# A change to a kernel

A Trainium2 kernel in raw Bass. Each change is traced through the code before it is run; then its result is given, and at the end why.

## The inputs

From the reference program:

~~~python
D_MODEL = 1024
BATCH = 1
SEQ = 512
DEPTH = 2
GRID_W = 64
CTX_LEN = 256
N_MIXERS = 2
GLA_HEADS = 4
GLA_DK = D_MODEL // 2
GLA_DV = D_MODEL
GLA_DK_HEAD = GLA_DK // GLA_HEADS
GLA_DV_HEAD = GLA_DV // GLA_HEADS
GLA_LOW_RANK = 16
GLA_GATE_NORM = 16.0
GLA_CHUNK = 64
ROPE_BASE = 10000.0
NA_HEADS = 16
NA_HEAD_DIM = D_MODEL // NA_HEADS
NA_KH = 8
NA_KW = 16
D_FF = 2816
CONV_W = 3
EPS = 1e-6
MLA_HEADS = 8
QK_NOPE_DIM = 64
QK_ROPE_DIM = 32
QK_HEAD_DIM = QK_NOPE_DIM + QK_ROPE_DIM
V_HEAD_DIM = 64
Q_LORA_RANK = 384
KV_LORA_RANK = 256
ROPE_THETA = 10000.0
Q_BLOCK = 128
RWKV_HEAD_DIM = 64
RWKV_HEADS = 4
RWKV_WIDTH = RWKV_HEADS * RWKV_HEAD_DIM
DECAY_LORA = 64
AAA_LORA = 64
GATE_LORA = 128
MV_LORA = 32
GN_EPS = 64e-5
CONV_WIDTH = 256
CONV_K = 3
D_FF_2 = 4 * D_MODEL
N_BRANCH = 3
NORM_EPS = 1e-6
GATE_COLS = N_BRANCH * D_MODEL
MLA_COLS = Q_LORA_RANK + KV_LORA_RANK + QK_ROPE_DIM
RWKV_COLS = 3 * RWKV_WIDTH + DECAY_LORA + AAA_LORA + GATE_LORA
def setup_inputs(seed=0):
    out = dict(first_inputs(seed))
    for name, value in second_inputs(seed + 1).items():
        if name != "x":
            out[name + "_2"] = value
    return out
def setup_inputs(seed=0):
    import zlib
    import numpy as np
    out = dict(_drawn_inputs(seed))
    spreads = {}
    factors = {'norm1_g': 4.235,
     'norm2_g': 4.04,
     'ffn_conv_b': 6.329,
     'gla_a_b': 3.822,
     'gla_norm_g': 7.955,
     'na_rpb': 8.0,
     'mla_q_a_norm_2': 8.0,
     'mla_kv_a_norm_2': 6.423,
     'mla_q_norm_2': 8.0,
     'mla_k_norm_2': 8.0,
     'rwkv_w2_2': 5.763,
     'rwkv_a0_2': 4.202,
     'rwkv_k_k_2': 2.858,
     'rwkv_k_a_2': 2.706,
     'rwkv_ln_w_2': 3.156,
     'rwkv_ln_b_2': 8.0,
     'rwkv_v_mu_2': 3.514,
     'rwkv_v0_2': 7.405}
    for name, (base, spread) in spreads.items():
        noise = np.random.default_rng([zlib.crc32(name.encode()), seed]).standard_normal(out[name].shape)
        drawn = base * np.exp(spread * noise) if base else spread * noise
        out[name] = __import__('jax').numpy.asarray(drawn.astype(out[name].dtype))
    for name, factor in factors.items():
        out[name] = (out[name] * factor).astype(out[name].dtype)
    return out
~~~

## The kernel

This version passes the check below. Parts that the changes do not touch are left out, as marked.

~~~python
import itertools
import numpy as np
import concourse.bass as bass
import concourse.mybir as mybir
F32 = mybir.dt.float32
I32 = mybir.dt.int32
FR = mybir.dt.float32r
ALU = mybir.AluOpType
ACT = mybir.ActivationFunctionType
AX = mybir.AxisListType
D = 1024
TL, TC = 512, 256
TA = TL + TC
NEG = -1e30
HG = 4
CH = 128
# ... lines 17 to 28 left out
    at, out = 0, {}
# ... lines 30 to 37 left out
    at, out = 0, {}
# ... lines 39 to 42 left out
def bc(ap, axis, n):
    dims = [list(x) for x in ap.ap]
    dims.insert(axis, [0, n])
    return bass.AP(ap.tensor, ap.offset, dims)
# ... lines 47 to 51 left out
        self.sem, self.count, self.end, self.slot, self.bank, self.maker = {}, {}, {}, {}, {}, {}
    def at(self, *key):
        if not key or key[0] is None:
            return None, 0
        if not self.sem:
            return None, 0
        return self.sem[key[0]], self.count[key]
    def ended(self, stage, engine):
        if not self.sem or (stage, engine) not in self.end:
# ... lines 61 to 64 left out
    def then_inc(self, sem, by):
        return self
# ... lines 67 to 70 left out
    def up(self, name, *key):
        by = 16 if self.name == "sp" else 1
        assert self.ev.maker.setdefault(name, self.name) == self.name, name
        n = self.n[name] = self.n.get(name, 0) + by
        if key or name not in self.ev.count:
            if self.ev.sem:
                assert n <= self.ev.count[(name,) + key], (name, key)
            else:
                self.ev.count[(name,) + key] = n
        if self.name != "sp":
            self.own = (name, n)
        return self.ev.sem.get(name), by
    def wait_ge(self, sem, n):
        if sem is None or n <= self.seen.get(sem.name, 0):
            return
        self.seen[sem.name] = n
        if self.eng is not None:
            self.eng.wait_ge(sem, n)
# ... lines 89 to 97 left out
    def mm(self, o, l, r, start, stop):
        return self.eng.matmul(o, lhsT=l, rhs=r, start=start, stop=stop) if self.eng else Nothing()
# ... lines 100 to 103 left out
    def f(self, o, i, func, bias=0.0, scale=1.0, total=None):
        self.behind()
        return self.eng.activation(o, i, func, bias=bias, scale=scale, accum_out=total) if self.eng else Nothing()
    def tt(self, o, a, b, op):
        self.behind()
        return self.eng.tensor_tensor(o, a, b, op) if self.eng else Nothing()
# ... lines 110 to 146 left out
    for _ in gen:
# ... lines 148 to 150 left out
        self.ev, self.PS, self.ids, self.size, self.freed, self.i = ev, PS, ids, size, freed, 0
    def take(self, *key):
        b = self.ids[self.i % len(self.ids)]
        self.i += 1
        self.ev.bank[key] = (b, self.size)
        before = []
        for j in range(b, b + self.size):
            if self.freed.get(j) not in before:
                before.append(self.freed.get(j))
            self.freed[j] = key
        return self.PS[:, 512 * b:512 * (b + self.size)], [x for x in before if x]
def program(nc, T, out, ctx):
    ev = Events()
    at = ev.at
# ... lines 165 to 179 left out
    NBt = ctx.enter_context(nc.sbuf_tensor("NBt", [128, 2 * TA + 2 * TL], F32))
# ... lines 181 to 196 left out
    PS = ctx.enter_context(nc.psum_tensor("PS", [128, 8 * 512], F32))
# ... lines 198 to 211 left out
        o, _ = VS[name]
# ... lines 213 to 224 left out
    def psum(*key):
        b, size = ev.bank.get(key, (0, 1))
        return PS[:, 512 * b:512 * (b + size)]
# ... lines 228 to 230 left out
        before = turn["used"].get(i)
# ... lines 232 to 250 left out
    def raw(key, n):
# ... lines 252 to 308 left out
    def emptied(pe, before):
        for x in before:
            pe.wait_ge(*at(*x))
# ... lines 312 to 496 left out
    L_COST, C_COST = [0.0] + [0.5] * 8, [0.2, 0.2, 1.4, 0.0, 1.4, 0.0]
# ... lines 498 to 516 left out
    def gla_steps():
        got = list(L_COST)
        for k in range(len(g_items)):
            lv = L_COST if k + 1 < len(g_items) else []
# ... lines 521 to 552 left out
        for _ in levels(0):
# ... lines 554 to 584 left out
        for _ in range(n):
# ... lines 586 to 628 left out
    def gla_pe(pe):
        rg = banks(range(8))
# ... lines 631 to 695 left out
        def back(h):
# ... lines 697 to 705 left out
            for n, c in enumerate(back_order):
                cs = slice(c * CH, c * CH + CH)
# ... lines 708 to 746 left out
        def levels(k):
# ... lines 748 to 750 left out
            for l in range(LEV + 2):
                if 1 <= l <= 2:
# ... lines 753 to 759 left out
                    for g in range(4):
                        rows, ts_ = slice(32 * g, 32 * g + 32), slice(256 * seg + 128 * x + 32 * g, 256 * seg + 128 * x + 32 * g + 32)
# ... lines 762 to 785 left out
        def chunks(k):
# ... lines 787 to 795 left out
            def values(x):
                c = 2 * seg + x
                cs = slice(c * CH, c * CH + CH)
# ... lines 799 to 855 left out
        for part, _ in enumerate(gla_run(levels, chunks, inputs, qk, v, gates, ready, back, finish, mods)):
            cur["rg"] = (banks([4, 5]), banks(range(8)))[part]
        pe.end("gla")
    def gla_act(act):
# ... lines 860 to 950 left out
        def back(h):
            yield from idles(2)
            for n, c in enumerate(back_order):
                yield
                if n:
                    cs = slice(c * CH, c * CH + CH)
# ... lines 957 to 1018 left out
    def gla_dve(dve):
# ... lines 1020 to 1051 left out
        def gates(h):
# ... lines 1053 to 1060 left out
            for d in (1, 0):
                lst = CH - 1 if d == 0 else 0
                f = (lambda a: a) if d == 0 else rev
                for c in range(6):
                    cs = slice(c * CH, c * CH + CH)
# ... lines 1066 to 1145 left out
        def chunks(k):
# ... lines 1147 to 1159 left out
            def outputs(x):
                c = 2 * seg + x
                cs = slice(c * CH, c * CH + CH)
# ... lines 1163 to 1331 left out
        st, segs, rg, split = f"f{i}", ffn_segs(i), banks(range(8)), ffn_split(i)
# ... lines 1333 to 1502 left out
        for _ in range(3):
# ... lines 1504 to 1516 left out
    def na_pe(pe):
        rg = banks(range(8))
# ... lines 1519 to 1527 left out
        def product(tl, name, full, wh, wl, t0, tn, per, between=None):
# ... lines 1529 to 1564 left out
        def scores(it):
# ... lines 1566 to 1572 left out
            for c, k0 in ((0, TC + NKEY[m]), (256, 0)):
                for hf in range(2):
                    rows = slice(64 * hf, 64 * hf + 64)
# ... lines 1576 to 1696 left out
    def na_pool(pool):
        pool.after("f0")
        def split_pool(p, tl):
# ... lines 1700 to 1702 left out
            for c in range(0, n, 512):
                cs = slice(c, c + 512)
                pool.tt(lo[:, cs], raw(("na" + p, tl), n)[:, cs], hi[:, cs].bitcast(F32), ALU.subtract).then_inc(
# ... lines 1706 to 1719 left out
        rg = banks(range(4, 8))
# ... lines 1721 to 1730 left out
    def final_dve(dve):
# ... lines 1732 to 1740 left out
        for j, x in enumerate((r_sum, q_sum)):
            dve.tt(chunked(x, 4), bc(ident, 1, 4), bc((r, q)[j], 2, 128), ALU.mult).then_inc(*dve.up("final", "fin_d", j))
# ... lines 1743 to 1768 left out
    def halve_act(act, n, *key):
        o = ev.slot.get(key, 0) * SLOT + 1024
        act.wait_ge(*loaded(*key))
        act.f(ringr[:, o:o + n], raw(key, n), ACT.Copy).then_inc(*act.up("t_hi", *key))
# ... lines 1773 to 1815 left out
    sa.at = a_at
# ... lines 1817 to 1919 left out
    def merge_dve(dve, l, gate, first, early=0, behind=0):
        for _ in range(behind):
            yield
        for n in range(8):
# ... lines 1924 to 1929 left out
            dve.tt(MG[n] if first else YB[:, 1, :], psum("mo", l, gate, n), YB[:, 0, :], ALU.mult).then_inc(*dve.up("mo", l, gate, n))
# ... lines 1931 to 1941 left out
    def mla_pe(pe, l):
        rg = banks(range(8))
        outs = []
        for j, tiles in ((0, (0, 1, 2)), (1, (0, 1, 2)), (0, (3,)), (1, (3,)), (2, M_ORDER)):
# ... lines 1946 to 1953 left out
            def part(k, t, low):
# ... lines 1955 to 1958 left out
                for g, cs in enumerate(cols):
                    o = outs[2 * t + g][:, 0:cs.stop - cs.start]
                    i = pe.mm(o, x, wh[:, k - k0, cs], k == 0 and not low, k == 7 and low)
                    if not low:
                        pe.mm(o, x, wl[:, k - k0, cs], False, False)
# ... lines 1964 to 1985 left out
        def front():
# ... lines 1987 to 1997 left out
            for t in range(4):
                ts_ = slice(128 * t, 128 * t + 128)
# ... lines 2000 to 2059 left out
            def take(self, *key):
                return cur["side"].take(*key)
# ... lines 2062 to 2081 left out
    def m_in_act(act, l, j):
        act.wait_ge(*loaded("m_in", l, j))
        act.wait_ge(*(at(*last_up(0)) if l else at("pr_full", "f1", j_value(1), 1, 0)))
        act.f(m_hi_at(l, j), raw(("m_in", l, j), 672 * M_CUT[j][1]), ACT.Copy).then_inc(*act.up("t_hi", "m_in", l, j))
    def m_in_pool(pool, l, j):
# ... lines 2087 to 2089 left out
        w = raw(("m_in", l, j), 672 * nk).rearrange("p (k c) -> p k c", k=nk)
# ... lines 2091 to 2093 left out
    def mla_act(act, l):
# ... lines 2095 to 2103 left out
        def front():
# ... lines 2105 to 2122 left out
            for t in range(4):
# ... lines 2124 to 2131 left out
                act.f(MV[:, t, :, :], kv[:, :, 1, :], ACT.Copy).then_inc(*act.up("mla_made", "mv", l, t))
# ... lines 2133 to 2154 left out
        def side():
            for j in range(6):
# ... lines 2157 to 2161 left out
                act.f(CC[j], psum("cv_c", l, j), ACT.Copy).then_inc(*act.up("cv_c", l, j))
# ... lines 2163 to 2168 left out
    def rope_tables(dve):
# ... lines 2170 to 2172 left out
        dve.tt(a.rearrange("p (c j) -> p c j", c=4), bc(rt_[3][:, 0:4], 2, 16), bc(freq, 1, 4), ALU.mult).then_inc(*dve.up("rt"))
# ... lines 2174 to 2189 left out
    def rope_gains(dve, l):
        dve.wait_ge(*at("mla_made", "rt_a", 1))
        for w in range(2):
            g = rgain[l][w]
            for half in range(2):
                a, b = slice(16 * half, 16 * half + 16), slice(16 - 16 * half, 32 - 16 * half)
                dve.tt(ropes[w][0][:, :, a], cosb, bc(g[:, a], 1, 4), ALU.mult).then_inc(*dve.up("rt"))
                dve.stt(ropes[w][1][:, :, a], sinb, 1.0 if half else -1.0, bc(g[:, b], 1, 4), ALU.mult, ALU.mult).then_inc(*dve.up("rt"))
    def swapped(x):
        return bass.AP(x.tensor, x.offset + 16, [list(d) for d in x.ap[:-1]] + [[-16, 2], [1, 16]])
    def mla_dve(dve, l):
# ... lines 2201 to 2203 left out
        def front():
# ... lines 2205 to 2219 left out
            for g in range(2):
                dve.tt(cdg[:, g, :, :], bc(ident, 1, 4), bc(ss8[:, 4 * g:4 * g + 4], 2, 128), ALU.mult).then_inc(*dve.up("mla_in", "cd", l, g))
            yield 10
            yield 5
            for t in range(4):
# ... lines 2225 to 2233 left out
                dve.tt(QKN[0][:, t, :, :].rearrange("p (b h) e -> p b h e", b=2), half_heads(psum("mla_in", "qn", l, t)).rearrange("p b (h e) -> p b h e", h=4),
                       bc(b4(r16[:, t, 0:8]), 3, 96), ALU.mult).then_inc(*dve.up("mla_in", "qn", l, t))
                kv = psum("mla_in", "kn", l, t).rearrange("p (h w e) -> p h w e", h=8, w=2)
                dve.tt(QKN[1][:, t, :, 0:64], kv[:, :, 0, :], bc(r16[:, t, 8:16], 2, 64), ALU.mult).then_inc(*dve.up("mla_in", "kn", l, t))
                dve.tt(QKN[1][:, t, :, 64:96], bc(kr[:, 32 * t:32 * t + 32], 1, 8), bc(r16[:, t, 8:16], 2, 32), ALU.mult).then_inc(*dve.up("mla_in", "rope"))
                x, q3 = QKN[0][:, t, :, 64:96], qrt.rearrange("p (h e) -> p h e", h=8)
                q4 = qrt.rearrange("p (h a j) -> p h a j", h=8, a=2)
                dve.tt(q4, swapped(x), bc(ropes[0][1][:, t, :].rearrange("p (a j) -> p a j", a=2), 1, 8), ALU.mult).then_inc(*dve.up("mla_in", "rope"))
                dve.tt(x, x, bc(ropes[0][0][:, t, :], 1, 8), ALU.mult).then_inc(*dve.up("mla_in", "rope"))
# ... lines 2243 to 2257 left out
        def spread(it):
# ... lines 2259 to 2263 left out
            dve.tt(mdg[z], bc(ident, 1, 2), bc(mst[z][:, 4:6], 2, 128), ALU.mult).then_inc(*dve.up("m_dg", l, it))
# ... lines 2265 to 2319 left out
    ra.at = s_base + 8 * TL
    C = ra(8 * 513).rearrange("p (k t) -> p k t", k=8)
    mx = ra(8 * TL).rearrange("p (k t) -> p k t", k=8)
    a_, g_ = (ra(2 * TL).rearrange("p (k t) -> p k t", k=2) for _ in range(2))
    sk = ra(2048)
    s_, kk = (sk[:, o:o + 1024].rearrange("p (k t) -> p k t", k=2) for o in (0, 1024))
    rtm = [ra(TL), ra(TL)]
# ... lines 2327 to 2331 left out
    rr, rk, rv = mx[:, 0:2, :], mx[:, 2:4, :], mx[:, 4:6, :]
# ... lines 2333 to 2336 left out
    AR = AR0.rearrange("p (k c w t) -> p k c w t", k=2, c=4, w=2)
    v4 = lambda z, n: z[:, n, :].rearrange("p (c t) -> p c t", c=4)
    vt, bt, ktk = (ra(1024).rearrange("p (c f) -> p c f", c=4) for _ in range(3))
    rm1, rml, rmlt = NBt[:, 2 * TA:2 * TA + TL], NBt[:, 2 * TA + TL:2 * TA + 2 * TL], ra(512)
# ... lines 2341 to 2346 left out
    MLb = w4(mx[:, 4:8, :].rearrange("p k t -> p (k t)"))
    LL, LT = w4(sk), w4(lt)
# ... lines 2349 to 2354 left out
    h2_ = lambda z: z[:, 0:256].rearrange("p (h t) -> p h t", h=2)
    rcol = lambda ap, hd: ap[:, (hd % 2) * 128:(hd % 2) * 128 + 128]
    rrow = lambda hd: slice(64 * (hd % 2), 64 * (hd % 2) + 64)
# ... lines 2358 to 2362 left out
    def rw_sp(sp, l):
# ... lines 2364 to 2372 left out
        o_, _ = CS["cmf"]
# ... lines 2374 to 2376 left out
        const(sp, "rw_m", rm1).then_inc(*sp.up("ld_masks"))
        const(sp, "rw_l", rml).then_inc(*sp.up("ld_masks"))
        const(sp, "rw_lt", rmlt).then_inc(*sp.up("ld_masks", l))
        for j in range(3, 8):
            tile(j)
        if l:
            stream(sp, ("rv1",), ("rw_in_full", "xv_full"), [(T["rw_v1"], 0, 8, 0, 32)])
        for n in range(8):
            merge_sp(sp, l, 0, T["mla_w_o"][l], 4, n)
    def rw_pe(pe, l):
        rg = banks(range(8))
        for n in range(8):
# ... lines 2389 to 2391 left out
            if n == 5:
                for i in range(2):
# ... lines 2394 to 2397 left out
                    pe.mm(o, bd64, rtm[i], True, True).then_inc(*pe.up("rw_in_full", "kn_full", l, i))
        if l:
            o, before = rg.take("rw_made", "xv")
            emptied(pe, before)
            tile_last(tile_pe(pe, l, o[0:32, :], 256, ("rv1",), False)).then_inc(*pe.up("rw_in_full", "xv_full"))
        def chain():
# ... lines 2404 to 2407 left out
            for j in range(3):
                for n in range(2):
                    cs = slice(n * 128, n * 128 + 128)
                    w, x = ((rw2[0:64, cs], mx[0:64, 6, :]), (ra2[64:128, cs], mx[64:128, 6, :]), (rg2[:, cs], mx[:, 7, :]))[j]
                    o, before = rg.take("rw_made", "wag", l, n, j)
                    emptied(pe, before)
                    pe.mm(o, w, x, True, True).then_inc(*pe.up("rw_in_full", "wag_full", l, n, j))
            yield
            if l:
                for n in range(2):
# ... lines 2418 to 2421 left out
                    pe.mm(o, rv2[0:32, n * 128:n * 128 + 128], dif[1][0:32, :], True, True).then_inc(*pe.up("rw_in_full", "vs_full", n))
            yield
            for j, src in enumerate((rv, a_, rk)):
# ... lines 2425 to 2428 left out
                for n in range(2):
# ... lines 2430 to 2433 left out
                    t.then_inc(*pe.up("rw_in_full", "tr_full", l, j, n))
# ... lines 2435 to 2437 left out
            for n in range(2):
                o, before = rg.take("rw_in", "bon", l, n)
                emptied(pe, before)
                pe.wait_ge(*at("rw_in", "rkb", l, n))
                pe.mm(o, bd64, rtm[n], True, True).then_inc(*pe.up("rw_in_full", "bon_full", l, n))
            yield
        def loop(n):
# ... lines 2445 to 2475 stand in the diff
                        o, before = rg.take("rw_copied", "N_a", l, n, c, step)
                        emptied(pe, before)
                        for hd in hds:
                            t = pe.mm(rcol(o, hd), nt[:, hd, :], nn[:, hd, :], True, True)
                        t.then_inc(*pe.up("rw_power_full", "N_full", l, n, c, step))
                    if step < 2:
                        o, before = rg.take("rw_power", "Nt_v", l, n, c, step)
                        emptied(pe, before)
                        for hd in hds:
                            t = pe.mm(rcol(o, hd), nn[:, hd, :], nt[:, hd, :], True, True)
                        t.then_inc(*pe.up("rw_power_full", "Nt_full", l, n, c, step))
                    if step:
                        o, before = rg.take("rw_power", "Y_v", l, n, c, step)
                        emptied(pe, before)
# ... lines 2490 to 2495 stand in the diff
                pe.wait_ge(*at("rw_power", "Y_v", l, n, c, 3))
                o, before = rg.take("rw_copied", "X0", l, n, c)
                emptied(pe, before)
# ... lines 2499 to 2505 stand in the diff
                    if c:
                        pe.mm(o, AR[rrow(hd), n, c, 0, :], M[rrow(hd), n, :], True, False)
                    pe.mm(o, MLb[:, hd, 2, :], vt[:, c, hs], c == 0, True).then_inc(*pe.up("rw_inverse_full", "Rs_full", l, c, hd))
                yield
                yield
# ... lines 2511 to 2516 stand in the diff
                    emptied(pe, before)
                    for hd in hds:
                        t = pe.mm(rcol(o, hd), LL[:, hd, lv, :], Y[:, hd, :], True, True)
                    t.then_inc(*pe.up("rw_inverse_full", "Wb_full", l, n, c, lv))
                    if lv < 3:
                        o, before = rg.take("rw_copied", "Wt", l, n, c, lv)
                        emptied(pe, before)
# ... lines 2524 to 2529 stand in the diff
                    o, before = rg.take("rw_inverse", "Yl", l, n, c, lv)
                    emptied(pe, before)
                    for hd in hds:
                        t = pe.mm(rcol(o, hd), Xm[:, hd, :], Wb[:, hd, :], True, True)
                    t.then_inc(*pe.up("rw_inverse_full", "Yl_full", l, n, c, lv))
                    if lv < 3:
                        pe.wait_ge(*at("rw_copied", "Wt", l, n, c, lv))
                        o, before = rg.take("rw_inverse", "Xl", l, n, c, lv)
                        emptied(pe, before)
                        for hd in hds:
                            t = pe.mm(rcol(o, hd), Y[:, hd, :], Wt[:, hd, :], True, True)
                        t.then_inc(*pe.up("rw_inverse_full", "Xl_full", l, n, c, lv))
# ... lines 2542 to 2544 left out
                o, before = rg.take("rw_copied", "U", l, n, c)
                emptied(pe, before)
                for hd in hds:
                    t = pe.mm(o[:, (hd % 2) * 64:(hd % 2) * 64 + 64], Y[:, hd, :], Rs[:, hd * 64:hd * 64 + 64], True, True)
                t.then_inc(*pe.up("rw_out_full", "U_full", l, n, c))
                yield
                yield
                pe.wait_ge(*at("rw_copied", "U", l, n, c))
                if c < 3:
                    o, before = rg.take("st_M", l, n, c)
                    emptied(pe, before)
                    for hd in hds:
                        hs = slice(hd * 64, hd * 64 + 64)
                        pe.mm(o[rrow(hd), 0:64], bt[:, c, hs], U[:, hs], True, False)
                        t = pe.mm(o[rrow(hd), 0:64], ktk[:, c, hs], vt[:, c, hs], False, True)
                    t.then_inc(*pe.up("rw_out_full", "M_full", l, n, c))
                o, before = rg.take("rw_copied", "yT", l, n, c)
                emptied(pe, before)
                for hd in hds:
                    o2, hs = o[rrow(hd), 0:128], slice(hd * 64, hd * 64 + 64)
                    if c:
                        pe.mm(o2, M[rrow(hd), n, :], AR[rrow(hd), n, c, 1, :], True, False)
                    pe.mm(o2, U[:, hs], MLb[:, hd, 1, :], c == 0, False)
                    t = pe.mm(o2, vt[:, c, hs], MLb[:, hd, 3, :], False, True)
                t.then_inc(*pe.up("rw_out_full", "yT_full", l, n, c))
# ... lines 2570 to 2572 left out
        rg = turn["rg8"] = banks(range(8))
        for n in range(2):
            o, before = rg.take("rw_normed", "ym", l, n)
            emptied(pe, before)
            pe.wait_ge(*at("rw_copied", "yT", l, n, 3))
            pe.mm(o, bd64, yT[:, n, :], True, True).then_inc(*pe.up("rw_in_full", "ym_full", l, n))
        o, before = rg.take("rw_normed", "yv", l, 0)
        emptied(pe, before)
        for n in range(2):
            pe.wait_ge(*at("rw_made", "y_sq", l, n))
            for c in range(4):
                t = pe.mm(o[:, 8 * n + 2 * c:8 * n + 2 * c + 2], rtm[n][:, 128 * c:128 * c + 128], bd64[:, 0:128:64], True, True)
        t.then_inc(*pe.up("rw_in_full", "yv_full", l))
    def spread_pe(pe, rg, l):
        pe.wait_ge(*at("rw_made", "yv_rs", l))
        for n in range(2):
            o, before = rg.take("rw_normed", "yw", l, n)
            emptied(pe, before)
            for c in range(4):
                for hd in range(2):
                    x = 8 * n + 2 * c + hd
                    t = pe.mm(o[rrow(hd), 128 * c:128 * c + 128], y_r[:, x:x + 1].broadcast_to([128, 64]), ident, True, True)
            t.then_inc(*pe.up("rw_in_full", "yw_full", l, n))
    def rw_act(act, l):
        halve_act(act, 1024, "rw", l, 0)
        act.after(f"m{l}")
        for n in range(8):
            halve_act(act, *((1024, "rw", l, n + 1) if n < 7 else (256, "rv1") if l else (1024, "mg", l, 0, 0)))
            act.wait_ge(*at("rw_full", l, n))
            act.f(C[:, n, 1:513], psum("rw_made", "r_c", l, n), ACT.Copy).then_inc(*act.up("rw_made", "r_c", l, n))
            for i in range(2):
                if n == 4:
                    act.wait_ge(*at("rw_in", "kk", l, i))
                    act.f(rtm[i], kk[:, i, :], ACT.Square).then_inc(*act.up("rw_made", "kk_sq", l, i))
                elif n == 6:
                    act.wait_ge(*at("rw_in", "kn_r", l, i))
                    act.f(rtm[i], rtm[i], ACT.Sqrt).then_inc(*act.up("rw_made", "kn_rs", l, i))
        if l:
            halve_act(act, 1024, "mg", l, 0, 0)
            act.wait_ge(*at("rw_in_full", "xv_full"))
            act.f(xv[0:32, 1:513], psum("rw_made", "xv")[0:32, :], ACT.Copy).then_inc(*act.up("rw_made", "xv"))
        def chain():
# ... lines 2615 to 2618 left out
            for j in range(3):
                for n in range(2):
                    act.wait_ge(*at("rw_in_full", "wag_full", l, n, j))
                    o = psum("rw_made", "wag", l, n, j)
                    if j < 2:
                        act.f((s_, a_)[j][:, n, :], o, ACT.Sigmoid, bias=V(f"{('w0', 'a0')[j]}{l}", n)).then_inc(*act.up("rw_made", "wag", l, n, j))
                    else:
                        act.f(g_[:, n, :], o, ACT.Copy).then_inc(*act.up("rw_made", "wag", l, n, j))
            yield
            if l:
                for n in range(2):
                    act.wait_ge(*at("rw_in_full", "vs_full", n))
                    act.f(rtm[n], psum("rw_made", "vs", n), ACT.Sigmoid, bias=V("v0", n)).then_inc(*act.up("rw_made", "vs", n))
# ... lines 2632 to 2640 left out
            for j, dst in enumerate((vt, bt, ktk)):
                for n in range(2):
                    act.wait_ge(*at("rw_in_full", "tr_full", l, j, n))
                    act.f(dst[:, :, n * 128:n * 128 + 128], psum("rw_made", "tr_in", l, j, n).rearrange("p (c f) -> p c f", c=4),
                          ACT.Copy).then_inc(*act.up("rw_made", "tr_in", l, j, n))
                if j == 0:
                    yield
                    yield
# ... lines 2649 to 2662 stand in the diff
                        act.wait_ge(*at("rw_power_full", "N_full", l, n, c, step))
                        if step == 1:
                            act.wait_ge(*at("rw_power_full", "Y_full", l, n, c, step))
                        act.wait_ge(*at("rw_power_full", "Nt_full", l, n, c, min(step, 1)))
                        if step:
                            act.wait_ge(*at("rw_power_full", "Y_full", l, n, c, step))
                        act.f(N[:, hp, :], h2_(psum("rw_copied", "N_a", l, n, c, step)), ACT.Copy).then_inc(*act.up("rw_copied", "N_a", l, n, c, step))
                    yield
                yield
                act.wait_ge(*at("rw_inverse_full", "X0_full", l, n, c))
                act.f(Xm[:, hp, :], h2_(psum("rw_copied", "X0", l, n, c)), ACT.Copy).then_inc(*act.up("rw_copied", "X0", l, n, c))
                yield
                for lv in range(1, 4):
                    yield
# ... lines 2677 to 2682 stand in the diff
                yield
                act.wait_ge(*at("rw_out_full", "U_full", l, n, c))
                act.f(U[:, n * 128:n * 128 + 128], psum("rw_copied", "U", l, n, c)[:, 0:128], ACT.Copy).then_inc(*act.up("rw_copied", "U", l, n, c))
                yield
                yield
                cs = slice(c * 128, c * 128 + 128)
                act.wait_ge(*at("rw_out_full", "yT_full", l, n, c))
                act.f(yT[:, n, cs], psum("rw_copied", "yT", l, n, c)[:, 0:128], ACT.Copy).then_inc(*act.up("rw_copied", "yT", l, n, c))
                yield
        rw_turns(chain(), loop, merge_act(act, l, 0))
        for n in range(2):
            act.wait_ge(*at("rw_normed", "ym", l, n))
            act.f(rtm[n], yT[:, n, :], ACT.Square, scale=1 / 8).then_inc(*act.up("rw_made", "y_sq", l, n))
    def rw_dve(dve, l):
        dve.after(f"m{l}")
        dve.memset(C[:, :, 0:1], 0.0).then_inc(*dve.up("rw_in", "r_c0"))
        for n in range(8):
# ... lines 2700 to 2702 left out
            for i in range(2):
                if n == 3:
                    dve.ts(kk[:, i, :], rk[:, i, :], V(f"k_k{l}", i), None, ALU.mult, None).then_inc(*dve.up("rw_in", "kk", l, i))
                elif n == 5:
                    dve.wait_ge(*at("rw_in_full", "kn_full", l, i))
                    dve.ts(rtm[i], psum("rw_in", "kn", l, i), 1e-24, None, ALU.max, None).then_inc(*dve.up("rw_in", "kn", l, i))
                    dve.recip(rtm[i], rtm[i]).then_inc(*dve.up("rw_in", "kn_r", l, i))
        for n in range(2):
            dve.wait_ge(*at("rw_made", "kn_rs", l, n))
            dve.tt(kk[:, n, :], kk[:, n, :], rtm[n], ALU.mult).then_inc(*dve.up("rw_in", "ka_"))
        dve.ts(omk, V(f"k_a{l}", 0, 2), -1.0, 1.0, ALU.mult, ALU.add).then_inc(*dve.up("rw_in", "omk"))
        def chain():
# ... lines 2715 to 2724 left out
            for n in range(2):
# ... lines 2726 to 2729 left out
                dve.stt(d4, bc(c4[:, :, 127], 2, 128), -0.5, c4, ALU.mult, ALU.add).then_inc(*dve.up("rw_in", "Dm", l, n))
            yield
            if l:
                for n in range(2):
                    dve.wait_ge(*at("rw_made", "vs", n))
                    dve.tt(dif[0], vfirst[:, n * TL:n * TL + TL], rv[:, n, :], ALU.subtract).then_inc(*dve.up("rw_in", "vf"))
                    dve.tt(dif[0], dif[0], rtm[n], ALU.mult).then_inc(*dve.up("rw_in", "vf"))
                    dve.tt(rv[:, n, :], rv[:, n, :], dif[0], ALU.add).then_inc(*(dve.up("rw_in", "rv", l) if n else dve.up("rw_in", "vf")))
            for n in range(2):
                dve.wait_ge(*at("rw_made", "wag", l, n, 1))
                dve.ts(dif[n], a_[:, n, :], V(f"k_a{l}", n), omk[:, n:n + 1], ALU.mult, ALU.add).then_inc(*dve.up("rw_in", "ka_"))
                dve.tt(rk[:, n, :], rk[:, n, :], dif[n], ALU.mult).then_inc(*dve.up("rw_in", "ka_"))
                dve.tt(a_[:, n, :], a_[:, n, :], kk[:, n, :], ALU.mult).then_inc(*dve.up("rw_in", "ka_"))
            for n in range(2):
                dve.stt(rtm[n], rr[:, n, :], V(f"r_k{l}", n), rk[:, n, :], ALU.mult, ALU.mult).then_inc(*dve.up("rw_in", "rkb", l, n))
# ... lines 2745 to 2747 left out
            for n in range(2):
                dve.stt(AR[:, n, :, 0, :], v4(kk, n), -1.0, EC[:, n, :, 0:128], ALU.mult, ALU.mult).then_inc(*dve.up("rw_in", "c_ar_"))
                dve.tt(AR[:, n, :, 1, :], v4(rr, n), EC[:, n, :, 1:129], ALU.mult).then_inc(*dve.up("rw_in", "c_ar_"))
                dve.tt(a_[:, n, :], a_[:, n, :], EN[:, n, :], ALU.mult).then_inc(*dve.up("rw_in", "c_ar_"))
                dve.tt(rk[:, n, :], rk[:, n, :], EN[:, n, :], ALU.mult).then_inc(*(dve.up("rw_in", "c_ar", l) if n else dve.up("rw_in", "c_ar")))
            for n in range(2):
                dve.wait_ge(*at("rw_in_full", "bon_full", l, n))
                dve.tt(bon[:, n, :], psum("rw_in", "bon", l, n), rv[:, n, :], ALU.mult).then_inc(*dve.up("rw_in", "bon", l, n))
            yield
# ... lines 2757 to 2778 stand in the diff
                        dve.wait_ge(*at("rw_power_full", "Nt_full", l, n, c, step))
                        if step:
                            dve.wait_ge(*at("rw_power_full", "Y_full", l, n, c, step))
                        dve.cp(Nt[:, hp, :], h2_(psum("rw_power", "Nt_v", l, n, c, step))).then_inc(*dve.up("rw_power", "Nt_v", l, n, c, step))
# ... lines 2783 to 2788 stand in the diff
                    dve.wait_ge(*at("rw_inverse_full", "Rs_full", l, c, hd))
                    dve.cp(Rs[:, hd * 64:hd * 64 + 64], psum("rw_inverse", "Rs", l, c, hd)[:, 0:64]).then_inc(*dve.up("rw_inverse", "Rs", l, c, hd))
                yield
                for lv in range(1, 4):
# ... lines 2793 to 2798 stand in the diff
                    if lv < 3:
                        dve.wait_ge(*at("rw_inverse_full", "Xl_full", l, n, c, lv))
# ... lines 2801 to 2806 stand in the diff
                if n and c == 3:
                    for z in range(2):
                        dve.wait_ge(*at("rw_inverse_full", "Wt_full", l, z, 3, 2))
                    turn["q_split"] = q_split(l)
                    turn["q_split"].dve(dve, 1)
                yield
                if c < 3:
                    src = psum("st_M", l, n, c)[:, 0:64]
                    dve.wait_ge(*at("rw_out_full", "M_full", l, n, c))
                    dve.wait_ge(*at("rw_out_full", "yT_full", l, n, c))
                    if c:
                        dve.tt(M[:, n, :], src, M[:, n, :], ALU.add).then_inc(*dve.up("st_M"))
                        src = M[:, n, :]
                    dve.ts(M[:, n, :], src, wm[:, n, c:c + 1], wm[:, n, c + 1:c + 2], ALU.mult, ALU.mult).then_inc(*dve.up("st_M", l, n, c))
                yield
        rw_turns(chain(), loop, merge_dve(dve, l, 0, False, behind=3))
        for n in range(2):
            dve.wait_ge(*at("rw_in_full", "ym_full", l, n))
            dve.stt(yT[:, n, :], psum("rw_normed", "ym", l, n), -1 / 64, yT[:, n, :], ALU.mult, ALU.add).then_inc(*dve.up("rw_normed", "ym", l, n))
    def rw_pool(pool, l):
        for n in range(8):
            halve_pool(pool, 1024, "rw", l, n)
        if l:
            halve_pool(pool, 256, "rv1")
        halve_pool(pool, 1024, "mg", l, 0, 0)
        def chain():
# ... lines 2833 to 2839 stand in the diff
    mh, ml = (t8(z) for z in GF)
    sg, tp = [scr[:, z * TL:z * TL + TL] for z in (0, 1)], [scr[:, z * TL:z * TL + TL] for z in (2, 3)]
    row = acc[:, 0:TL]
    upt = [scr[:, 24 * TL + z * TL:25 * TL + z * TL] for z in range(2)]
    ms_at = lambda k, t0, tn: (MF[0][:, k * TL:k * TL + TL], MF[0][:, (8 + k) * TL:(9 + k) * TL])
    mg_at = lambda k, t0, tn: (MF[1][:, k * TL:k * TL + TL], MF[1][:, (8 + k) * TL:(9 + k) * TL])
# ... lines 2846 to 2872 left out
    def tail_pe(pe, l):
        rg, split = turn["rg8"], q_split(l)
        for j, (what, q, n) in enumerate(q_groups()):
            first = what == "up" and q == 0 and n == 0
# ... lines 2877 to 2880 left out
            products(pe, rg, split, j, 8, (LOW,), src, ready, lambda t, s: (f"q{l}", j, t, s), q_freed(l, what, q, n),
                     (lambda: rstd_pe(pe, rg, f"p{l}", (LAT,), ("ss_p",))) if first else (lambda: spread_pe(pe, rg, l)) if j == 0 else None)
            if first:
# ... lines 2884 to 2897 left out
    def tail_act(act, l):
# ... lines 2899 to 2901 left out
        for j, (what, q, n) in enumerate(q_groups()):
# ... lines 2903 to 2908 left out
            for t in range(2):
                k = 2 * n + t
                if what == "gate":
# ... lines 2912 to 2917 left out
                    act.f(mh[:, k, :], MG[k], ACT.Copy).then_inc(*act.up("merge_made", "q_mh", l, k))
                elif what == "merge" or what == "down" and q == 3 and l == 0:
# ... lines 2920 to 2926 left out
                elif what == "up":
# ... lines 2928 to 2931 left out
                    act.f(mg_at(k, 0, TL)[0], upt[t], ACT.Copy).then_inc(*act.up("mlp_made", "q_hi", l, q, k))
        act.end(f"s{l}")
    def tail_dve(dve, l):
        split = turn["q_split"]
        dve.wait_ge(*at("rw_in_full", "yv_full", l))
# ... lines 2937 to 2939 left out
        for n in range(2):
            dve.wait_ge(*at("rw_in_full", "yw_full", l, n))
# ... lines 2942 to 2944 left out
        for j, (what, q, n) in enumerate(q_groups()):
# ... lines 2946 to 2951 left out
            for t in range(2):
# ... lines 2953 to 2961 left out
                elif what == "up":
# ... lines 2963 to 2967 left out
            for k in (2 * n, 2 * n + 1):
# ... lines 2969 to 2972 left out
                elif what == "up":
# ... lines 2974 to 3080 left out
def constants():
    CS, NC = const_spec()
    c = np.zeros((128, NC), np.float32)
    def put(name, a, rows=slice(0, 128)):
        o, n = CS[name]
        c[rows, o:o + n] = a
# ... lines 3087 to 3104 left out
    rows, cols = (pos // 64).astype(np.float32), (pos % 64).astype(np.float32)
    ang = np.zeros((128, TL), np.float32)
    for p in range(128):
        ang[p] = (rows if p < 64 else cols) * inv[p % 32]
# ... lines 3109 to 3113 left out
        same = (j // (2 * hs)) == (q // (2 * hs))
# ... lines 3115 to 3122 left out
    lv = [lo & (i[:, None] // 16 == i[None, :] // 16)]
    for s in (32, 64, 128):
        lv.append(lo & (i[:, None] // s == i[None, :] // s) & (i[:, None] // (s // 2) != i[None, :] // (s // 2)))
    put("rw_l", np.concatenate(lv, 1))
    put("rw_lt", np.concatenate([x.T for x in lv], 1))
    put("causal", np.concatenate([np.zeros((128, 384)), np.where(i[:, None] >= i[None, :], 0.0, NEG)], 1))
    return c
def layout(inp):
# ... lines 3131 to 3167 left out
    for m, k0 in enumerate((0, 64, 192, 256)):
        q, k = 128 * m + np.arange(128)[:, None], k0 + np.arange(256)[None, :]
        first = np.clip(q // 8 - 8, 0, 48)
        dr, dc = k % 8 - q % 8 + 7, np.clip(k // 8 - q // 8 + 15, 0, 30)
        inside = (k // 8 >= first) & (k // 8 < first + 16)
# ... lines 3173 to 3198 left out
~~~

## The check

Each version is built for the chip and then run in the instruction-level simulator with its race detector on. The run must end, and the outputs must be finite and agree with the reference within bounds. A version can fail by a data race, a semaphore race, a deadlock, NaN or inf, wrong values, a read of memory that it has not written, or a refusal by the build. The simulator fills memory that was never written with NaN and refuses most reads of bytes that still belong to an earlier tile.

## Change 1, to the kernel above

~~~diff
--- before.py
+++ after.py
@@ -2445,31 +2445,38 @@
             rg = banks(range(3 * n, 3 * n + 3))
             hds = (2 * n, 2 * n + 1)
             pe.wait_ge(*at("rw_made", "tr_in", l, 2, 1))
+            def triangles(c):
+                cs = slice(c * 128, c * 128 + 128)
+                o, before = rg.take("rw_copied", "raw", l, n, c)
+                emptied(pe, before)
+                for x, hd in enumerate(hds):
+                    rows = rrow(hd)
+                    pe.mm(o[:, 128 * x:128 * x + 128], a_[rows, n, cs], AR[rows, n, c, 0, :], True, True)
+                    t = pe.mm(o[:, 256 + 128 * x:384 + 128 * x], AR[rows, n, c, 0, :], a_[rows, n, cs], True, True)
+                t.then_inc(*pe.up("rw_mask_full", "raw_full", l, n, c))
+            def weights(c, hd):
+                rows, cs = rrow(hd), slice(c * 128, c * 128 + 128)
+                o, before = rg.take("rw_masked", "MLb", l, c, hd)
+                emptied(pe, before)
+                pe.mm(o[:, 0:128], a_[rows, n, cs], AR[rows, n, c, 1, :], True, True)
+                pe.mm(o[:, 128:384], rk[rows, n, cs], AR[rows, n, c, :, :].rearrange("p w t -> p (w t)"), True, True).then_inc(
+                    *pe.up("rw_mask_full", "ML_full", l, c, hd))
+            triangles(0)
+            yield
+            yield
+            yield
             for c in range(4):
                 cs = slice(c * 128, c * 128 + 128)
-                if c:
-                    pe.wait_ge(*at("st_M", l, n, c - 1))
-                for hd in hds:
-                    rows = rrow(hd)
-                    rhs = AR[rows, n, c, :, :].rearrange("p w t -> p (w t)")
-                    o, before = rg.take("rw_masked", "MLb", l, c, hd)
-                    emptied(pe, before)
-                    pe.mm(o[:, 0:256], a_[rows, n, cs], rhs, True, True)
-                    pe.mm(o[:, 256:512], rk[rows, n, cs], rhs, True, True).then_inc(*pe.up("rw_mask_full", "ML_full", l, c, hd))
-                    yield
-                for hd in hds:
-                    o, before = rg.take("rw_masked", "LL", l, c, hd)
-                    emptied(pe, before)
-                    pe.mm(o[:, 0:128], AR[rrow(hd), n, c, 0, :], a_[rrow(hd), n, cs], True, True).then_inc(*pe.up("rw_mask_full", "LL_full", l, c, hd))
-                    yield
-                yield
-                pe.wait_ge(*at("rw_masked", "Y0", l, n, c))
                 nn, nt = LL[:, :, 0, :], LT[:, :, 0, :]
                 for step in range(4):
                     if step:
                         pe.wait_ge(*at("rw_copied", "N_a", l, n, c, step - 1))
+                    else:
+                        pe.wait_ge(*at("rw_masked", "L0", l, n, c))
                     if step in (1, 2):
                         pe.wait_ge(*at("rw_power", "Nt_v", l, n, c, step - 1))
+                    if step == 1:
+                        pe.wait_ge(*at("rw_masked", "Y0", l, n, c))
                     if step > 1:
                         pe.wait_ge(*at("rw_power", "Y_v", l, n, c, step - 1))
                     if step < 3:
@@ -2490,6 +2497,8 @@
                         for hd in hds:
                             t = pe.mm(rcol(o, hd), nn[:, hd, :], Y[:, hd, :], True, True)
                         t.then_inc(*pe.up("rw_power_full", "Y_full", l, n, c, step))
+                    if step > 1:
+                        weights(c, hds[step - 2])
                     yield
                     nn, nt = N, Nt
                     yield
@@ -2499,7 +2508,10 @@
                 for hd in hds:
                     t = pe.tr(rcol(o, hd), Y[:, hd, :], ident)
                 t.then_inc(*pe.up("rw_inverse_full", "X0_full", l, n, c))
+                if c:
+                    pe.wait_ge(*at("st_M", l, n, c - 1))
                 for hd in hds:
+                    pe.wait_ge(*at("rw_masked", "MLb", l, c, hd))
                     o, before = rg.take("rw_inverse", "Rs", l, c, hd)
                     emptied(pe, before)
                     o, hs = o[:, 0:64], slice(hd * 64, hd * 64 + 64)
@@ -2511,6 +2523,7 @@
                 pe.wait_ge(*at("rw_copied", "X0", l, n, c))
                 pe.wait_ge(*at("rw_inverse", "Rs", l, c, hds[1]))
                 for lv in range(1, 4):
+                    pe.wait_ge(*at("rw_masked", "Ll", l, n, c, lv))
                     if lv > 1:
                         pe.wait_ge(*at("rw_inverse", "Xl", l, n, c, lv - 1))
                     o, before = rg.take("rw_inverse", "Wb", l, n, c, lv)
@@ -2524,6 +2537,8 @@
                         for hd in hds:
                             t = pe.mm(rcol(o, hd), LT[:, hd, lv, :], Xm[:, hd, :], True, True)
                         t.then_inc(*pe.up("rw_inverse_full", "Wt_full", l, n, c, lv))
+                    elif c < 3:
+                        triangles(c + 1)
                     yield
                     yield
                     pe.wait_ge(*at("rw_inverse", "Wb", l, n, c, lv))
@@ -2649,14 +2664,23 @@
             yield
         def loop(n):
             hp = slice(2 * n, 2 * n + 2)
+            def raw_in(c):
+                act.wait_ge(*at("rw_mask_full", "raw_full", l, n, c))
+                if c:
+                    act.wait_ge(*at("rw_masked", "Ll", l, n, c - 1, 3))
+                else:
+                    act.wait_ge(*at("rw_in_full", "bon_full", l, n))
+                act.f(rtm[n], psum("rw_copied", "raw", l, n, c), ACT.Copy).then_inc(*act.up("rw_copied", "raw", l, n, c))
+            yield
+            raw_in(0)
+            yield
+            yield
             for c in range(4):
                 if n and c == 3:
                     for z in range(2):
                         act.wait_ge(*at("rw_out_full", "M_full", l, z, 2))
                     turn["q_split"] = q_split(l)
                     turn["q_split"].act(act, 1)
-                for _ in range(5):
-                    yield
                 for step in range(4):
                     yield
                     if step < 3:
@@ -2677,6 +2701,8 @@
                     if lv < 3:
                         act.wait_ge(*at("rw_inverse_full", "Wt_full", l, n, c, lv))
                         act.f(Wt[:, hp, :], h2_(psum("rw_copied", "Wt", l, n, c, lv)), ACT.Copy).then_inc(*act.up("rw_copied", "Wt", l, n, c, lv))
+                    elif c < 3:
+                        raw_in(c + 1)
                     yield
                     yield
                     yield
@@ -2757,22 +2783,32 @@
         def loop(n):
             hp, hds = slice(2 * n, 2 * n + 2), (2 * n, 2 * n + 1)
             dve.wait_ge(*at("rw_made", "tr_in", l, 2, 1))
+            raws = [h2_(rtm[n][:, 256 * z:256 * z + 256]) for z in range(2)]
+            def level(z, w):
+                x, mask = ((LT, rmlt), (LL, rml))[z]
+                return dve.tt(x[:, hp, w, :], raws[z], bc(mask[:, 128 * w:128 * w + 128], 1, 2), ALU.mult)
+            def first(c):
+                dve.wait_ge(*at("rw_copied", "raw", l, n, c))
+                if c:
+                    dve.wait_ge(*at("rw_power_full", "Nt_full", l, n, c - 1, 0))
+                else:
+                    dve.wait_ge(*at("ld_masks", l))
+                level(0, 0).then_inc(*dve.up("rw_masked", "LT"))
+                level(1, 0).then_inc(*dve.up("rw_masked", "L0", l, n, c))
+            def weights(c, hd):
+                dve.wait_ge(*at("rw_mask_full", "ML_full", l, c, hd))
+                if c:
+                    dve.wait_ge(*at("rw_out_full", "yT_full", l, n, c - 1))
+                dve.tt(MLb[:, hd, 1:4, :], psum("rw_masked", "MLb", l, c, hd)[:, 0:384].rearrange("p (w t) -> p w t", w=3),
+                       rm1[:, 128:512].rearrange("p (w t) -> p w t", w=3), ALU.mult).then_inc(*dve.up("rw_masked", "MLb", l, c, hd))
+            yield
+            yield
+            first(0)
+            yield
             for c in range(4):
-                for hd in hds:
-                    yield
-                    dve.wait_ge(*at("rw_mask_full", "ML_full", l, c, hd))
-                    dve.wait_ge(*at("ld_masks", l))
-                    if c:
-                        dve.wait_ge(*at("rw_out_full", "yT_full", l, n, c - 1))
-                    dve.tt(MLb[:, hd, :, :].rearrange("p w t -> p (w t)"), psum("rw_masked", "MLb", l, c, hd), rm1, ALU.mult).then_inc(*dve.up("rw_masked", "MLb", l, c, hd))
-                    dve.tt(LT[:, hd, :, :], bc(MLb[:, hd, 0, :], 1, 4), rmlt.rearrange("p (w t) -> p w t", w=4), ALU.mult).then_inc(*dve.up("rw_masked", "LT"))
-                for hd in hds:
-                    yield
-                    dve.wait_ge(*at("rw_mask_full", "LL_full", l, c, hd))
-                    dve.tt(LL[:, hd, :, :], bc(psum("rw_masked", "LL", l, c, hd)[:, 0:128], 1, 4), rml.rearrange("p (w t) -> p w t", w=4),
-                           ALU.mult).then_inc(*dve.up("rw_masked", "LL", l, c, hd))
+                if c:
+                    dve.wait_ge(*at("rw_out_full", "U_full", l, n, c - 1))
                 dve.tt(Y[:, hp, :], LT[:, hp, 0, :], bc(ident, 1, 2), ALU.add).then_inc(*dve.up("rw_masked", "Y0", l, n, c))
-                yield
                 for step in range(4):
                     yield
                     if step < 2:
@@ -2783,6 +2819,11 @@
                     if step:
                         dve.wait_ge(*at("rw_power_full", "Y_full", l, n, c, step))
                         dve.tt(Y[:, hp, :], h2_(psum("rw_power", "Y_v", l, n, c, step)), Y[:, hp, :], ALU.add).then_inc(*dve.up("rw_power", "Y_v", l, n, c, step))
+                    if step == 1:
+                        level(0, 1).then_inc(*dve.up("rw_masked", "LT"))
+                        level(1, 1).then_inc(*dve.up("rw_masked", "Ll", l, n, c, 1))
+                    elif step > 1:
+                        weights(c, hds[step - 2])
                     yield
                 yield
                 for hd in hds:
@@ -2793,6 +2834,11 @@
                     yield
                     dve.wait_ge(*at("rw_inverse_full", "Wb_full", l, n, c, lv))
                     dve.cp(Wb[:, hp, :], h2_(psum("rw_inverse", "Wb", l, n, c, lv))).then_inc(*dve.up("rw_inverse", "Wb", l, n, c, lv))
+                    if lv == 1:
+                        level(0, 2).then_inc(*dve.up("rw_masked", "LT"))
+                        level(1, 2).then_inc(*dve.up("rw_masked", "Ll", l, n, c, 2))
+                    elif lv == 2:
+                        level(1, 3).then_inc(*dve.up("rw_masked", "Ll", l, n, c, 3))
                     yield
                     yield
                     dve.wait_ge(*at("rw_inverse_full", "Yl_full", l, n, c, lv))
@@ -2801,6 +2847,8 @@
                     dve.tt(Y[:, hp, :], h2_(psum("rw_inverse", "Yl", l, n, c, lv)), Y[:, hp, :], ALU.add).then_inc(*dve.up("rw_inverse", "Yl", l, n, c, lv))
                     if lv < 3:
                         dve.tt(Xm[:, hp, :], h2_(psum("rw_inverse", "Xl", l, n, c, lv)), Xm[:, hp, :], ALU.add).then_inc(*dve.up("rw_inverse", "Xl", l, n, c, lv))
+                    elif c < 3:
+                        first(c + 1)
                     yield
                 yield
                 yield
@@ -2833,7 +2881,7 @@
             for _ in range(6):
                 yield
         def loop(n):
-            for _ in range(4 * 31):
+            for _ in range(3 + 4 * 26):
                 yield
         rw_turns(chain(), loop, merge_pool(pool, l, 0, False))
     t8 = lambda z: z[:, :].rearrange("p (k t) -> p k t", k=8)
~~~

### Trace

1. Hunks in order.
- PE, opening: the per-head MLb and LL blocks go. `triangles(c)` fills one bank "raw" with four 128-column products for both heads. `weights(c, hd)` fills 384 columns of a bank "MLb". Three opening yields, then waits on L0 and Y0.
- PE, steps: `weights(c, hds[step - 2])` at steps 2 and 3.
- PE, before Rs: the `st_M` wait moves here, with a new MLb wait.
- PE, levels: a wait on Ll; `triangles(c + 1)` at lv 3.
- ACT: `raw_in(c)` copies the raw bank to `rtm[n]`; 5 yields removed per chunk, 3 added in front.
- ACT, levels: `raw_in(c + 1)` at lv 3.
- DVE: `level`, `first`, `weights` replace the old masking; Y0 waits for U_full.
- DVE, steps and levels: levels 1, 2, 3 spread out; `first(c + 1)` at lv 3.
- Pool: `3 + 4 * 26` yields.

2. Yields. Old chunk: 31. PE loses 2 + 2 + 1 = 5, DVE 2 + 2 + 1 = 5, ACT 5; each has 26 left and 3 in front. Slot 0: PE `triangles(0)`; slot 1: ACT `raw_in(0)`; slot 2: DVE `first(0)`; slot 3: PE step 0. The queues stay in step with Pool's 107.

3. Does the three-bank rotation wait on something later? Takes for c = 0: raw0, N0, Nt0, N1 (on raw0), Nt1, Y1, N2, Y2, ML0 (on Y1), Y3 (on N2), ML1 (on Y2), X0 (on ML0), Rs0 (on Y3), Rs1 (on ML1), Wb1 (on X0), Wt1, Yl1, Xl1, Wb2, Wt2, Yl2, Xl2, Wb3 (on Wt2), raw1 (on Yl2), Yl3 (on Xl2), U (on Wb3), st_M (on raw1), yT (on Yl3). The next chunk has N0 on U and Nt0 on st_M. ML0 is emptied by DVE at step 2, before X0. raw1 is emptied by ACT at lv 3, whose waits are raw_full and Ll(0,3), issued by DVE at lv 2. None depends on a later PE item. The last chunk has neither raw nor st_M: Wb3, Yl3, U, yT. No cycle appears.

4. Is `rtm[n]` free at the first raw copy? PE last reads it in `pe.mm(o, bd64, rtm[n], ...)` with `bon_full`; `raw_in(0)` waits for exactly that. For c = 1 the last reader is `level(1, 3)`, marked Ll(0,3), which `raw_in(1)` waits for. The later Square into `rtm[n]` waits for `ym`, behind yT of c = 3. This buffer is ordered.

5. Layout. Raw columns 0:256 hold `a_`ᵀ·AR0 for two heads, 256:512 the transposed product. `raws[0]` goes with LT and rmlt, `raws[1]` with LL and rml, as the old forms did. The old LT was also multiplied by rm1's first block; rmlt is the transpose of `lv`, each a subset of `lo`. The rm1 construction is left out, but the old LL used rml with no rm1, so the pair agrees. MLb: columns 0:128 go to slot 1 and 128:384 to slots 2 and 3, masked by `rm1[:, 128:512]`. Slot 0 has no reader left in the printed lines. LT level 3 is never written, and Wt reads only lv 1 and 2.

6. Overwrites of LL and LT. Level 0: the PE reads only at step 0, since `nn, nt = N, Nt` follows; `first(c)` waits for Nt_full(c-1, 0), issued after N. Level 1 at step 1 of c comes after DVE waited for the lv 1 results of c-1. Level 2 is written at lv 1 and level 3 at lv 2, with readers of c-1 long waited for. Y0 waits for U_full(c-1), the last PE reader of Y. MLb waits for yT_full(c-1). Each rewrite has its wait.

7. Reads by PE. Step 0 waits for L0, whose increment follows the LT one on the same DVE semaphore. Step 1's Y product waits for Y0. Rs waits for MLb and st_M(c-1), and M has no earlier reader in the chunk. Wb waits for Ll(lv), which covers LT(lv) too. The removed waits all have a successor. `ld_masks` is waited for in `first(0)`, before every mask use.

8. The four matmuls of `triangles`. `rows = rrow(hd)` is 0:64 for x = 0 and 64:128 for x = 1. The contraction therefore has 64 rows, and the operands start at partition 0 for one head and 64 for the other: two different row tiles of the array. Outputs: `o[:, 128 * x:128 * x + 128]` and `o[:, 256 + 128 * x:384 + 128 * x]`, all 128 partitions, one `o` from one `rg.take`. For n = 0 the first take has bank 0. Order: row tile 0 to columns 0:128, row tile 0 to 256:384, row tile 64 to 128:256, row tile 64 to 384:512.

9. Is anything between the second and third matmul? No wait, no semaphore; only the last carries `then_inc`. The Trainium skill's PSUM page says that different row tiles cannot access the same PSUM bank at the same time, that software must synchronise them, and that two such TensorE writes into one bank and quadrant raise a collision, at 4 or more fp32 columns as an error. Disjoint columns do not help, as the collision is by bank and quadrant. Here the columns number 128 and all four quadrants are shared. The skill's TensorE page says matmuls on distinct row groups run concurrently, about 4 ns apart, so queue order does not separate them.

10. Did the removed code do this? The old blocks took one bank per head: `rg.take("rw_masked", "MLb", l, c, hd)` and `rg.take("rw_masked", "LL", l, c, hd)`, the second for only 128 columns. Rs, whose first product has 64 rows, still takes one bank per head for 64 columns. The products sharing a bank between heads (N_a, Wb, Yl) contract over all 128 partitions. yT has row-tiled products in one bank, but its heads land on partitions 0:64 and 64:128, different quadrants. So the change newly merges two row tiles into one bank and quadrant.

11. The new `weights` uses one head, hence one row tile, per bank; that place is free of the conflict. The q_split buffers are in left-out lines, so overlap with the moved accesses cannot be judged there.

12. Weighing. Buffers, waits, rotation and values hold in the printed lines. The one fault is in `triangles`: two row tiles write one PSUM bank with nothing ordering them, met at chunk 0 of the first loop. The forecast is a PSUM bank conflict; the remaining doubt is whether the race detector takes two PE matmuls as ordered by their queue, in which case the version passes.

Verdict before the run: it fails with a data race (chance of passing: 42 in 100).

### Result

The version failed with a data race.

~~~text
PsumBankConflict: PSUM bank conflict (core 0): PE WRITE(PS) and the earlier PE WRITE(PS) both use PSUM bank 0, partitions 0-31, and nothing orders them: the earlier instruction is PE instruction #10621 and engine PE is only synchronized with PE instructions through #10597. PSUM collision: two Tensor Engine matmuls from different row tiles (stationary operands at SBUF partitions 0 and 64, tiling mode 64x128) write the same PSUM bank quadrant (partitions 0-127 and 0-127) without ordering. The PE array runs different row tiles of one tiling mode concurrently; on trn2 this is NRT error 1004 (PSUM_COLLISION) at 4 or more fp32 columns per matmul and silently wrong sums at 1-2 columns.
Prior Instruction I-12865 :  PE Matmult out=[dt.float32@PS_set+256:[[4096, 128], [1, 128]]] in=[dt.float32@scr_set+16392:[[30600, 64], [1, 128]], dt.float32@scr_set+23560:[[30600, 64], [1, 128]]] start_tensor_calc=True stop_tensor_calc=True tile_size=(64, 128) tile_position=(0, 0) 
Current Instruction I-12866 :  PE Matmult out=[dt.float32@PS_set+128:[[4096, 128], [1, 128]]] in=[dt.float32@scr_set+1981960:[[30600, 64], [1, 128]], dt.float32@scr_set+1974792:[[30600, 64], [1, 128]]] start_tensor_calc=True stop_tensor_calc=True tile_size=(64, 128) tile_position=(64, 0) 
~~~

## Trying a fix

Steps 8 and 9 found this: I-12865 is head 0's second product at PS_set+256, tile position (0, 0). I-12866 is head 1's first at PS_set+128, position (64, 0). A repair must separate them; a wait keeps the one-bank copy and rotation.

~~~diff
--- before.py
+++ after.py
@@ -2454,4 +2454,7 @@
                     pe.mm(o[:, 128 * x:128 * x + 128], a_[rows, n, cs], AR[rows, n, c, 0, :], True, True)
                     t = pe.mm(o[:, 256 + 128 * x:384 + 128 * x], AR[rows, n, c, 0, :], a_[rows, n, cs], True, True)
+                    if not x:
+                        t.then_inc(*pe.up("rw_mask_full", "raw_half", l, n, c))
+                        pe.wait_ge(*at("rw_mask_full", "raw_half", l, n, c))
                 t.then_inc(*pe.up("rw_mask_full", "raw_full", l, n, c))
             def weights(c, hd):
~~~

The second product of row tile 0 signals its completion and PE waits for it before the first product of row tile 64. The increment precedes its wait, so no cycle arises, and both passes count it alike. ACT still waits for the later `raw_full`. The remaining risk is a fault that the early stop hid, likely in the reuse of mask or q_split buffers in left-out lines. A pass is more likely than not. Chance of passing: 72 in 100.

The patched version passed the check.

The run confirms that ordering the two row tiles is enough for the check; the patched version was not run on a chip. The wait on `raw_half` cures the fault and keeps the one bank and the one ACT copy. It gives up the overlap of the two heads' products. Separate banks per head would be another mend. The forecast's guess at hidden faults in left-out lines was not borne out.

## Why change 1 failed

The rule is in the message and on the Trainium skill's PSUM page: different row tiles of one tiling mode may not write one bank and quadrant at the same time, and software must order them. The replaced blocks obeyed it by taking a fresh bank per head for `"MLb"` and `"LL"`. A chip would be harmed too: the page reports error 1004 at 4 or more fp32 columns, and each product here has 128 (not run on a chip).

The trace in hindsight. The trace's forecast was right, and steps 8 and 9 decided it. Step 10 rightly sets apart Rs (one bank per head) and yT (heads on different partitions). The recounts hold: 31 - 5 = 26 yields and 3 + 4 * 26 = 107. The patched version keeps the three-bank rotation of step 3 and passed, so no deadlock lay behind the first fault. The failing run settles step 12's doubt: the checker does not take PE queue order as ordering row tiles. Step 5 left the rm1 construction open and step 11 the q_split buffers, both because lines are left out; the passing run shows no fault at either.

To carry over. When a change packs products of several heads into one PSUM bank, check the start partitions of their operands: products on different row tiles that share a bank and quadrant need separate banks or an ordering wait, even with disjoint columns on one engine.
